# A change to a kernel

A Trainium2 kernel in Tile. Each change is traced through the code before it is run; then its result is given, and at the end why.

## The inputs

From the reference program:

~~~python
D_MODEL = 1024
BATCH = 1
SEQ = 256
DEPTH = 1
N_MEM = 256
EPS = 1e-6
NEG = -1e30
A_HEADS = 16
A_HEAD_DIM = 64
A_WIDTH = A_HEADS * A_HEAD_DIM
MOBA_BLOCK = 256
MOBA_TOPK = 3
MOBA_Q_CHUNK = 32
ROPE_THETA = 10000.0
B_HEADS = 8
B_KEY_DIM = 128
B_VAL_DIM = D_MODEL // B_HEADS
B_KEY_WIDTH = B_HEADS * B_KEY_DIM
B_VAL_WIDTH = B_HEADS * B_VAL_DIM
HGRN_CHUNK = 64
X_HEADS = 4
X_HEAD_DIM = D_MODEL // X_HEADS
FFN_HIDDEN = ((8 * D_MODEL + 3 * 256 - 1) // (3 * 256)) * 256
IN_WIDTHS = (A_WIDTH, A_WIDTH, A_WIDTH, B_KEY_WIDTH, B_KEY_WIDTH, B_VAL_WIDTH, B_VAL_WIDTH, D_MODEL, D_MODEL)
IN_WIDTH = A_WIDTH * 3 + B_KEY_WIDTH * 2 + B_VAL_WIDTH * 2 + D_MODEL * 2
kernel_name = "hybrid_moba_hgrn2_griffin_merge"
_drawn_inputs = setup_inputs
def setup_inputs(seed: int = 0) -> dict:
    key = jax.random.key(seed)
    ks = jax.random.split(key, 24)
    f32 = jnp.float32
    def w(k, shape, fan_in):
        return jax.random.normal(k, shape, f32) * (fan_in ** -0.5)
    def gain(k, shape):
        return 1.0 + 0.02 * jax.random.normal(k, shape, f32)
    x = jax.random.normal(ks[0], (BATCH, SEQ, D_MODEL), f32)
    mem = jax.random.normal(ks[1], (BATCH, N_MEM, D_MODEL), f32)
    offs = jax.random.randint(ks[2], (BATCH, 1), 0, 1024, dtype=jnp.int32)
    positions = offs + jnp.arange(SEQ, dtype=jnp.int32)[None, :]
    return {
        "x": x,
        "mem": mem,
        "positions": positions,
        "norm_mix_g": gain(ks[3], (DEPTH, D_MODEL)),
        "w_in": w(ks[4], (DEPTH, D_MODEL, IN_WIDTH), D_MODEL),
        "hgrn_lb_logits": 0.5 * jax.random.normal(ks[5], (DEPTH + 1, B_KEY_WIDTH), f32),
        "hgrn_norm_g": gain(ks[6], (DEPTH, B_VAL_WIDTH)),
        "w_br_attn": w(ks[7], (DEPTH, A_WIDTH, D_MODEL), A_WIDTH),
        "w_br_hgrn": w(ks[8], (DEPTH, B_VAL_WIDTH, D_MODEL), B_VAL_WIDTH),
        "w_out": w(ks[9], (DEPTH, D_MODEL, D_MODEL), D_MODEL),
        "norm_x_g": gain(ks[10], (DEPTH, D_MODEL)),
        "norm_mem_g": gain(ks[11], (DEPTH, D_MODEL)),
        "wq_x": w(ks[12], (DEPTH, D_MODEL, D_MODEL), D_MODEL),
        "wkv_x": w(ks[13], (DEPTH, D_MODEL, 2 * D_MODEL), D_MODEL),
        "wo_x": w(ks[14], (DEPTH, D_MODEL, D_MODEL), D_MODEL),
        "norm_ffn_g": gain(ks[15], (DEPTH, D_MODEL)),
        "w_ffn_in": w(ks[16], (DEPTH, D_MODEL, 2 * FFN_HIDDEN), D_MODEL),
        "w_ffn_out": w(ks[17], (DEPTH, FFN_HIDDEN, D_MODEL), FFN_HIDDEN),
        "final_norm_g": gain(ks[18], (D_MODEL,)),
    }
def setup_inputs(seed=0):
    import zlib
    import numpy as np
    out = dict(_drawn_inputs(seed))
    spreads = {}
    factors = {'norm_mix_g': 5.455,
     'hgrn_lb_logits': 2.782,
     'hgrn_norm_g': 7.919,
     'norm_x_g': 8.0,
     'norm_mem_g': 8.0,
     'norm_ffn_g': 17.293,
     'final_norm_g': 8.442}
    for name, (base, spread) in spreads.items():
        noise = np.random.default_rng([zlib.crc32(name.encode()), seed]).standard_normal(out[name].shape)
        drawn = base * np.exp(spread * noise) if base else spread * noise
        out[name] = __import__('jax').numpy.asarray(drawn.astype(out[name].dtype))
    for name, factor in factors.items():
        out[name] = (out[name] * factor).astype(out[name].dtype)
    return out
~~~

## The kernel

This version passes the check below. Parts that the changes do not touch are left out, as marked.

~~~python
import itertools
from contextlib import ExitStack
import numpy as np
import concourse.bass as bass
import concourse.bacc as bacc
import concourse.tile as tile
from concourse import mybir
from concourse.bass_utils import run_bass_kernel_spmd
F32 = mybir.dt.float32
F32R = mybir.dt.float32r
I32 = mybir.dt.int32
AF = mybir.ActivationFunctionType
ALU = mybir.AluOpType
AX = mybir.AxisListType
PSUM = bass.MemoryType.PSUM
S, D, NK = 256, 1024, 8
AH, HD = 16, 64
BH = 8
XH, XD = 4, 256
FH = 2816
NF = FH // 128
EPS = 1e-6
# ... lines 23 to 29 stand in the diff
TWO_PI = 6.283185307179586
RND = 12582912.0
C_ID, C_MA, C_IF = 0, 128, 512
C_W = 544
V_MIX, V_X, V_MEM, V_FFN, V_HG, V_L0, V_L1 = (8 * i for i in range(7))
def plan():
    order = []
    def tgroup(name, base):
        return [("T", name, base + c * 512, kh) for c in range(2) for kh in range(2)]
    order += [("T", "w_in", 4096 + c * 512, kh) for kh in range(2) for c in range(2)]
    order += [("F", "w_in", 3 * 1024 + c * 256) for c in range(4)]
    for base in (5, 2, 0, 1, 6):
        order += tgroup("w_in", base * 1024)
    order += tgroup("w_in", 8 * 1024) + tgroup("w_in", 7 * 1024)
# ... lines 44 to 76 left out
SPACING = 9
TURNS = {6: (0,), 10: (1,), 12: (2,), 19: (3,), 21: (4,), 28: (5,), 30: (6,), 38: (7,), 41: (8,)}
MIDWAY = {45: (9,)}
def lay(ws):
    out = np.empty((len(ORDER), 128, 2048), np.float32)
    for i, u in enumerate(ORDER):
        if u[0] == "F":
            w = ws[u[1]][:, u[2]:u[2] + 256]
            out[i].reshape(128, 8, 256)[...] = w.reshape(8, 128, 256).transpose(1, 0, 2)
        elif u[0] == "T":
            w = ws[u[1]][u[3] * 512:(u[3] + 1) * 512, u[2]:u[2] + 512]
# ... lines 88 to 93 stand in the diff
            o = out[i].reshape(128, 4, 512)
            for m in range(2):
                w = ws["w_ffn_in"][u[2] * 512:(u[2] + 1) * 512, m * FH + u[1] * 256:m * FH + (u[1] + 1) * 256]
                o[:, :, m * 256:(m + 1) * 256] = w.reshape(4, 128, 256).transpose(1, 0, 2)
        else:
            w = ws["w_ffn_out"][u[1] * 256:(u[1] + 1) * 256]
            out[i].reshape(128, 2, 1024)[...] = w.reshape(2, 128, 1024).transpose(1, 0, 2)
    return out
def constants():
    c = np.zeros((128, C_W), np.float32)
    c[:, C_ID:C_ID + 128] = np.eye(128)
# ... lines 105 to 112 left out
    for i, (L, lo, hi) in enumerate(((1, 0, 1), (2, 0, 2), (4, 2, 4), (4, 0, 2), (8, 0, 8), (16, 8, 16), (16, 0, 8))):
        m[:, i] = (p // (2 * L) == t // L) & (p % (2 * L) >= lo) & (p % (2 * L) < hi)
    return c, m.reshape(128, 448)
# ... lines 116 to 119 left out
def build(tc, A, out):
    nc = tc.nc
    V, SC, G, PE, SY = nc.vector, nc.scalar, nc.gpsimd, nc.tensor, nc.sync
    with ExitStack() as ctx:
        def pool(name, bufs, **k):
            return ctx.enter_context(tc.tile_pool(name=name, bufs=bufs, **k))
        cp = pool("cp", 1)
        wr, wh, wl = pool("wr", 3), pool("wh", 3), pool("wl", 3)
        bp = pool("bp", 1)
        ta, tb, pt = pool("ta", 7), pool("tb", 2), pool("pt", 2)
# ... lines 130 to 133 left out
        def big(tag, name, shape=(128, 8, 256), dt=F32):
            return bp.tile(list(shape), dt, name=name, tag=tag)
        def t2(name, shape=(128, 512)):
            return ta.tile(list(shape), F32, name=name, tag="ta")
        def t2b(name, shape=(128, 512)):
            return tb.tile(list(shape), F32, name=name, tag="tb")
        def small(name, shape):
            return sp.tile([128] + list(shape), F32, name=name)
        def piece(ap, a):
            flat = ap.rearrange("p c -> (p c)")
            return flat[128 * a.start:128 * a.stop].rearrange("(p c) -> p c", p=128)
        def bank(name, shape=(128, 512)):
            return sm.tile(list(shape), F32, name=name, tag="sm")
        cst = cp.tile([128, C_IF], F32, name="cst")
        gv = cp.tile([128, 90], F32, name="gv")
        lm = cp.tile([128, 448], I32, name="lm")
        ifq, posi = gv[:, 56:88], gv[:, 88:90].bitcast(I32)
        nhalf = cp.tile([128, 4], F32, name="nhalf")
        ident = cst[:, C_ID:C_ID + 128]
        H = big("B0", "H", (128, 2, 1024))
        ones = cp.tile([128, 1], F32, name="ones")
        V.memset(nhalf, -0.5)
        V.memset(ones, 1.0)
        ready = {}
        made, at = [0], [0]
        def prep(tags=None, raw=None):
            i = made[0]
            made[0] += 1
            first = i < 2
            if raw is None:
                raw = wr.tile([128, 2048], F32, name="raw", tag="raw")
            if tags is None:
                hi = wh.tile([128, 2048], F32R, name="hi", tag="hi")
                lo = wl.tile([128, 2048], F32R, name="lo", tag="lo")
            else:
                hi = big(tags[0], "hix", (128, 2048), F32R)
                lo = big(tags[1], "lox", (128, 2048), F32R)
# ... lines 171 to 197 stand in the diff
            todo = list(later)
            later.clear()
            for f in todo:
                f()
            for g in list(bg):
                if next(g, 0) == 0:
                    bg.remove(g)
        def start(g):
            bg.append(g)
# ... lines 207 to 221 stand in the diff
            u = t2("ku", (128, 256))
            SC.activation(u, ps[:, 1], AF.Copy)
            V.tensor_tensor(dst, ps[:, 0], u, op=ALU.add)
        def gemm_f(X2, evict):
            w = by_k(nxt(), 8)
            for m in range(2):
                a = slice(m * 128, (m + 1) * 128)
                ps = mm.tile([128, 2, 256], F32, name="psf", tag="mm")
                for k in range(8):
                    PE.matmul(ps, w[0][:, k, a], X2[:, :, k], start=k == 0, stop=False)
# ... lines 232 to 242 stand in the diff
            for kh in range(2):
                w = by_k(nxt(), 4)
                for t in range(2):
                    t_part(pss[t], w, X, t, kh)
                    if between:
                        between.pop(0)()
                    if kh == 1:
                        evict(t, pss[t])
                tick()
        def split(src, hi, lo, scale=None):
            if scale is None:
                SC.activation(hi, src, AF.Copy)
                V.tensor_tensor(lo, src, hi.bitcast(F32), op=ALU.subtract)
            else:
                SC.activation(hi, src, AF.Copy, scale=scale)
                V.scalar_tensor_tensor(lo, src, scale, hi.bitcast(F32), op0=ALU.mult, op1=ALU.subtract)
        def rstd_of(ssq, name, n=2, mult=1.0 / D, eps=EPS):
            v = small("v_", [n])
            V.tensor_scalar(v, ssq, mult, eps, op0=ALU.mult, op1=ALU.add)
            r = cp.tile([128, n], F32, name="r_" + name)
            G.tensor_tensor(r, v, nhalf[:, :n], op=ALU.pow)
            return r
        def rows_of(r, name, tag):
            b = bank("rb")
            for t in range(2):
                PE.transpose(b[:, t * 128:(t + 1) * 128], r[:, t:t + 1].to_broadcast([128, 128]), ident)
            o = cp.tile([128, 256], F32, name="rows_" + name, tag=tag)
            SC.activation(o, b[:, :256], AF.Copy)
            return o
        def square(raw, c):
            a = slice(2 * c, 2 * c + 2)
            SC.activation(raw[:, a], raw[:, a], AF.Square)
            if c % 2 == 1:
                b = slice(2 * c - 2, 2 * c)
                V.tensor_tensor(raw[:, a], raw[:, a], raw[:, b], op=ALU.add)
        def feature_sum(raw):
            V.tensor_tensor(raw[:, 2:4], raw[:, 2:4], raw[:, 6:8], op=ALU.add)
            V.tensor_tensor(raw[:, 2], raw[:, 2], raw[:, 3], op=ALU.add)
        def feature_rstd(raw, name):
            ps = bank("ssq", (128, 2))
            for t in range(2):
                PE.matmul(ps[:, t:t + 1], raw[:, 2, t * 128:(t + 1) * 128], ones, start=True, stop=True)
            return rstd_of(ps, name)
        XX = big("P2", "XX", (128, 2, 8, 256), F32R)
        Xh, Xl = XX[:, 0], XX[:, 1]
        X = (Xh, Xl)
# ... lines 289 to 324 stand in the diff
            posf = small("posf", [2])
            G.tensor_copy(posf, posi)
            q = cp.tile([128, 7, 2, 32], F32, name="rt")
            ang, m, mh, ml, r, t, u = (q[:, i] for i in range(7))
            for i in range(2):
                G.tensor_scalar(ang[:, i], ifq, posf[:, i:i + 1], None, op0=ALU.mult)
            def rnd(o, src, c):
                G.tensor_scalar(o, src, c, None, op0=ALU.mult)
                G.tensor_scalar(o, o, RND, None, op0=ALU.add)
                G.tensor_scalar(o, o, RND, None, op0=ALU.subtract)
# ... lines 335 to 340 left out
            G.tensor_tensor(ml, m, mh, op=ALU.subtract)
            yield 1
            acc(r, mh, -D1, ang)
            acc(r, ml, -D1, r)
            yield 1
# ... lines 346 to 349 left out
            yield 1
# ... lines 351 to 357 left out
            yield 1
# ... lines 359 to 363 left out
            for _ in range(4):
                yield 1
            tc.keep_in_program_order(SC.activation(m, r, AF.Sin))
            tc.keep_in_program_order(SC.activation(mh, t, AF.Sin))
# ... lines 368 to 376 left out
        next(rt)
        next(rt)
        lbt = cp.tile([128, 8], F32, name="lbt")
        oml = cp.tile([128, 8], F32, name="oml")
        l0, l1 = gv[:, V_L0:V_L0 + 8], gv[:, V_L1:V_L1 + 8]
        lx, le = (cp.tile([128, n], F32, name=z) for z, n in (("lx", 8), ("le", 16)))
        V.tensor_tensor(lx, l0, l1, op=ALU.max)
        V.tensor_tensor(le[:, 0:8], l0, lx, op=ALU.subtract)
        V.tensor_tensor(le[:, 8:16], l1, lx, op=ALU.subtract)
        SC.activation(le, le, AF.Exp)
# ... lines 387 to 392 left out
        QP, KS = QK[:, 0], QK[:, 1]
        QQ = big("B6", "QQ", (128, 16, 192))
        gate_a = cp.tile([128, 8], F32, name="gate_a")
        gate_b = cp.tile([128, 8], F32, name="gate_b")
        V.tensor_scalar(gate_a, oml, 0.5, None, op0=ALU.mult)
        V.tensor_tensor(gate_b, lbt, gate_a, op=ALU.add)
        v4 = "p h (a b) -> p (h a) b"
        def turned(th, c, use):
            def turn():
                for b in range(2):
                    bk = bank("fT_", (128, 2, 256))
                    for j in range(2):
                        for t in range(2):
                            PE.transpose(bk[:, j, t * 128:(t + 1) * 128],
# ... lines 407 to 409 left out
        def ev_f(c):
            th = {}
            def use(h0, bk):
                for j in range(2):
                    h = h0 + j
                    dst = fT[:, 2 * h:2 * h + 2].rearrange("p a b -> p (a b)")
                    if j == 0:
                        SC.activation(dst, bk[:, j], AF.Identity, scale=gate_a[:, h:h + 1], bias=gate_b[:, h:h + 1])
# ... lines 418 to 420 left out
                a = slice(2 * h0, 2 * h0 + 4)
                SC.activation(KS[:, a], fT[:, a], AF.Copy, scale=-1.0, bias=1.0)
            def ev(t, ps):
                th[t] = t2("fth")
                SC.activation(th[t], ps, AF.Tanh, scale=r_half[:, t:t + 1])
# ... lines 426 to 428 left out
        def ev_q(c):
            def ev(m, ps):
                a = slice(4 * c + 2 * m, 4 * c + 2 * m + 2)
                u = t2b("qu", (128, 256))
                halves(u, ps)
                V.tensor_tensor(u, u, rows_x, op=ALU.mult)
                q = QQ[:, a, 64:192]
                SC.activation(q, u.rearrange("p (a b) -> p a b", a=2), AF.Silu)
                V.tensor_tensor(QP[:, a], q, fT[:, a], op=ALU.mult)
                odd = QP[:, a].rearrange("p a (b c) -> p a b c", c=2)[:, :, :, 1]
                SC.activation(QQ[:, a, 0:64], odd, AF.Copy)
# ... lines 440 to 466 stand in the diff
            SC.activation(junk[:, t], H[:, t], AF.Square, accum_out=ssqx[:, t:t + 1])
        r_x = rstd_of(ssqx, "x")
        next(rt)
        next(rt)
        r_half = cp.tile([128, 2], F32, name="r_half")
        V.tensor_scalar(r_half, r_x, 0.5, None, op0=ALU.mult)
        ev = ev_f(0)
        for t in range(2):
            ev(t, pss[0][t])
        tick()
        w = by_k(nxt(), 4)
        ev = ev_f(1)
        for t in range(2):
            t_part(pss[1][t], w, X, t, 1)
            ev(t, pss[1][t])
# ... lines 482 to 487 left out
        Tt = big("B14", "Tt", (128, 2048))
# ... lines 489 to 498 left out
        def level_one(g, bs):
            for b in bs:
                a0 = 8 * g + 2 * b
                ps = bank("l1", (128, 2, 192))
                for j in range(2):
                    PE.matmul(ps[:, j], KS[:, a0 + j], QQ[:, a0 + j], start=True, stop=True)
                V.tensor_tensor(at3[:, a0:a0 + 2], ps[:, :, 64:192], bc(ident, 2, 1), op=ALU.mult)
                _, up = blocks(at3[:, a0:a0 + 2], 1)
                V.copy_predicated(up[:, :, :, 0], bc(lm[:, 0:64], 2, 1), ps[:, :, 0:64])
        def widen(g, L, parts="qkt"):
            ga = slice(8 * g, 8 * g + 8)
            T1 = tview(L, g).rearrange("p a (i w) -> p a i w", w=2)
            T0, Tq = T1[:, :, :, 0], T1[:, :, :, 1]
            if L < 64:
                _, qs = blocks(QP[:, ga], L)
                kf, _ = blocks(KS[:, ga], L)
# ... lines 515 to 528 left out
        def pair_queries(g, L):
            ga = slice(8 * g, 8 * g + 8)
            n = 32 // L
            mv = [QQ[:, ga, 64 * i:64 * i + 64] for i in range(3)]
            SC.activation(mv[0].rearrange("p a (i j) -> p a i j", j=L), blocks(QP[:, ga], L)[1], AF.Copy)
            widen(g, L, "qt")
            wide = blocks(QP[:, ga], 2 * L)[1]
            SC.activation(mv[1].rearrange("p a (i j) -> p a i j", j=2 * L), wide, AF.Copy)
# ... lines 537 to 539 left out
        def pair_levels(g, L, bs):
            for b in bs:
                a0 = 8 * g + 2 * b
                ps = bank("lp", (128, 2, 192))
                for j in range(2):
                    PE.matmul(ps[:, j], KS[:, a0 + j], QQ[:, a0 + j], start=True, stop=True)
# ... lines 546 to 551 left out
        def level(g, M):
            ga = slice(8 * g, 8 * g + 8)
            if M == 32:
                ps = bank("lv", (128, 8, 32))
                for j in range(8):
                    for w in range(2):
                        r = slice(64 * w, 64 * w + 32)
                        PE.matmul(ps[r, j], KS[:, 8 * g + j, r],
                                  QP[:, 8 * g + j, 64 * w + 32:64 * w + 64], start=True, stop=True)
                for w in range(2):
                    r = slice(64 * w, 64 * w + 32)
                    V.tensor_copy(at3[r, ga, 64 * w + 32:64 * w + 64], ps[r])
            elif M == 64:
                ps = bank("lv", (128, 8, 64))
                for j in range(8):
                    PE.matmul(ps[0:64, j], KS[:, 8 * g + j, 0:64], QP[:, 8 * g + j, 64:128],
                              start=True, stop=True)
                V.tensor_copy(at3[0:64, ga, 64:128], ps[0:64])
            else:
                ps = bank("lv", (128, 4, 128))
                for j in range(4):
                    PE.matmul(ps[:, j], KS[:, 8 * g + 2 * j], QP[:, 8 * g + 2 * j + 1],
                              start=True, stop=True)
                SC.activation(AT[:, 16 + 4 * g:20 + 4 * g], ps, AF.Copy)
        def hgrn():
            yield 1
            for g in range(2):
                level_one(g, (0, 1))
                yield 1
# ... lines 581 to 583 left out
                yield 1
            for L in (2, 8):
                for g in range(2):
                    pair_levels(g, L, (0, 1))
                    yield 1
# ... lines 589 to 593 left out
                    yield 1
            for M in (32, 64, 128):
                for g in range(2):
# ... lines 597 to 599 left out
                    yield 1
        def hgrn_out(obh, obl):
            for g in range(2):
                for t in range(2):
                    ps = bank("ho", (128, 4, 128))
                    for j in range(4):
                        h = 4 * g + j
                        a = slice(h * 128, (h + 1) * 128)
                        if t == 0:
                            PE.matmul(ps[:, j], AT[:, 2 * h], Vb[:, 0, a], start=True, stop=True)
                        else:
                            PE.matmul(ps[:, j], AT[:, 16 + h], Vb[:, 0, a], start=True, stop=False)
                            PE.matmul(ps[:, j], AT[:, 2 * h + 1], Vb[:, 1, a], start=False, stop=True)
                    on = t2b("hon", (128, 4, 128))
                    SC.activation(on, ps, AF.Copy)
# ... lines 615 to 617 left out
                    V.tensor_reduce(ssq, sq, axis=AX.X, op=ALU.add)
                    V.tensor_scalar(v, ssq, 1.0 / 128.0, 128.0 * EPS, op0=ALU.mult, op1=ALU.add)
                    G.tensor_tensor(r, v, nhalf, op=ALU.pow)
                    a = slice(g * 512, (g + 1) * 512)
# ... lines 622 to 624 left out
                    yield 1
            for b in range(4):
                ps = bank("hT", (128, 2, 256))
                for j in range(2):
                    h = 2 * b + j
                    for t in range(2):
                        PE.transpose(ps[:, j, t * 128:(t + 1) * 128], sog[:, t, h * 128:(h + 1) * 128], ident)
                for j in range(2):
                    h = 2 * b + j
                    split(ps[:, j], obh[:, h], obl[:, h], gv[:, V_HG + h:V_HG + h + 1])
                yield 1
        where = {u: i for i, u in enumerate(ORDER)}
        scr = {}
        def block(q, name):
            i, kh = {"11": (1, 0), "21": (1, 1), "12": (0, 0), "22": (0, 1)}[name]
            return A["w"][where["I", q + i, kh]]
        def block_sums():
            def add(t, q, name):
                tc.keep_in_program_order(G.dma_start(t, block(q, name), accum_op=ALU.add, max_dma_last_dim=8192))
# ... lines 644 to 646 left out
            for g, q in enumerate(DOUBLES):
# ... lines 648 to 650 left out
                at_step(i, lambda t=t3, q=q: tc.keep_in_program_order(SY.dma_start(t, block(q, "22"))))
                at_step(i + 6, lambda t=t1, q=q: tc.keep_in_program_order(SY.dma_start(t, block(q, "11"))))
                at_step(i + 4, lambda t=t3, q=q: add(t, q, "12"))
                at_step(i + 10, lambda t=t1, q=q: add(t, q, "12"))
                at_step(i + 8, lambda t=t2_, t3=t3: tc.keep_in_program_order(SY.dma_start(t, t3)))
                at_step(i + 12, lambda t=t2_, q=q: add(t, q, "11"))
                if g == 0:
                    t4 = dr.tile([128, 2048], F32, name="t4")
                    scr[q]["P4"] = t4
                    at_step(i + 16, lambda t=t4, t2_=t2_: tc.keep_in_program_order(SY.dma_start(t, t2_)))
                    at_step(i + 20, lambda t=t4, q=q: add(t, q, "21"))
            for i in range(max(steps) + 1):
                for f in steps.get(i, ()):
                    f()
                yield 1
# ... lines 666 to 672 left out
        next(hg)
        start(hg)
        def ev_v(dst, c, r):
            def ev(t, ps):
                SC.activation(dst[:, t, c * 512:(c + 1) * 512], ps, AF.Copy, scale=r[:, t:t + 1])
            return ev
        Vb = big("B7", "Vb", (128, 2, 1024))
        for c in range(2):
            gemm_t(X, ev_v(Vb, c, r_x))
        va = big("B4", "va", (128, 2, 1024))
        for c in range(2):
            gemm_t(X, ev_v(va, c, r_x))
        drain(rt)
# ... lines 686 to 708 left out
        def duo(hp):
# ... lines 710 to 715 left out
            for ps in ss:
                p = t2("ap", (128, 384))
                mx, nm, sums = small("amx", [2]), small("anm", [2]), small("asum", [2])
# ... lines 719 to 732 left out
            for p in pr:
                pT = bank("aT", (128, 384))
                for i in range(3):
                    a = slice(i * 128, (i + 1) * 128)
                    PE.transpose(pT[:, a], p[:, a], ident)
                q = pt.tile([128, 384], F32, name="pT", tag="pt")
                SC.activation(q, pT, AF.Copy)
                pts.append(q)
            yield 1
            po = bank("ao", (128, 256))
            for t in range(2):
                for e, (r, q) in enumerate(zip(rows, pts)):
                    h = 2 * hp + e
                    PE.matmul(po[r, t * 128:256], va[:, t, h * 64:(h + 1) * 64], q[:, 256 * t:256 + 128 * t],
                              start=t == 0, stop=t == 1, skip_group_check=True)
            split(po, oah[:, hp], oal[:, hp])
        def attention():
            yield 1
            live = []
            made = 0
            for i in range(AH):
                for g in list(live):
                    if next(g, 0) == 0:
                        live.remove(g)
                if made < AH // 2 and i % 3 != 2:
                    g = duo(made)
                    next(g)
                    live.append(g)
                    made += 1
                yield 1
            assert made == AH // 2 and not live
# ... lines 764 to 767 left out
        def ev_og(c):
            def ev(t, ps):
                th = t2("oth")
                xs = t2b("oxs")
                SC.activation(th, ps, AF.Tanh, scale=r_half[:, t:t + 1])
                SC.activation(xs, ps, AF.Copy, scale=r_half[:, t:t + 1])
# ... lines 774 to 776 left out
        for c in range(2):
            gemm_t(X, ev_og(c))
# ... lines 779 to 782 left out
        tbt = big("B14", "tbt", (128, 2, 1024))
        def ev_g(dst, c):
            def ev(t, ps):
                SC.activation(dst[:, t, c * 512:(c + 1) * 512], ps, AF.Tanh, scale=r_half[:, t:t + 1])
# ... lines 787 to 792 left out
        def ev_ya(c):
            def ev(t, ps):
                a = slice(c * 512, (c + 1) * 512)
# ... lines 796 to 798 left out
                def turn():
                    bk = bank("mT", (128, 4, 128))
                    for j in range(4):
                        PE.transpose(bk[:, j], d[:, j * 128:(j + 1) * 128], ident)
                    ks, ts = slice(4 * c, 4 * c + 4), slice(t * 128, (t + 1) * 128)
# ... lines 804 to 807 left out
        for c in range(2):
            gemm_t(X, ev_g(tbt, c))
        tat = big("B7", "tat", (128, 2, 1024))
        for c in range(2):
            gemm_t(X, ev_g(tat, c))
        drain(ho)
# ... lines 814 to 817 left out
        drain(ag)
        mraw = big("B11", "mraw")
        SY.dma_start(mraw, A["mT"])
        M2 = big("P0", "M2", (128, 2, 8, 256), F32R)
        Mh, Ml = M2[:, 0], M2[:, 1]
        def memory():
            raw = mraw
            yield 1
            yield 1
            for k in range(8):
                split(raw[:, k], Mh[:, k], Ml[:, k], gv[:, V_MEM + k:V_MEM + k + 1])
                if k % 2 == 1:
                    square(raw, k // 2)
                if k in (2, 5, 7):
                    yield 1
            feature_sum(raw)
            yield 1
            mem["r"] = feature_rstd(raw, "m")
            yield 1
# ... lines 837 to 845 left out
        ssq1 = cp.tile([128, 2, 2], F32, name="ssq1")
        ssq2 = cp.tile([128, 2, 2], F32, name="ssq2")
        def add_h(t, c, ps, scale, ssq):
            d = H[:, t, c * 512:(c + 1) * 512]
            if scale is None:
                V.tensor_tensor(d, ps, d, op=ALU.add)
            else:
                V.scalar_tensor_tensor(d, ps, scale, d, op0=ALU.mult, op1=ALU.add)
            j = t2b("hjunk")
# ... lines 855 to 862 left out
        def turn_h1(b):
            ps = bank("h1T", (128, 2, 256))
            for j in range(2):
                for t in range(2):
                    k = 2 * b + j
                    PE.transpose(ps[:, j, t * 128:(t + 1) * 128], H[:, t, k * 128:(k + 1) * 128], ident)
            for j in range(2):
                k = 2 * b + j
                split(ps[:, j], h1h[:, k], h1l[:, k], gv[:, V_X + k:V_X + k + 1])
        def h1_work():
            yield 1
            yield 1
            turn_h1(0)
            turn_h1(1)
            yield 1
            yield 1
            turn_h1(2)
            turn_h1(3)
            one["r16"] = cp.tile([128, 2], F32, name="r16")
# ... lines 882 to 887 left out
        drain(mg)
# ... lines 889 to 892 left out
        def ev_sum(dh, dl, c):
            def ev(m, ps):
                t = t2b("kx", (128, 256))
                halves(t, ps)
                d = 2 * c + m
                SC.activation(dh[:, d], t, AF.Copy)
                G.tensor_tensor(dl[:, d], t, dh[:, d].bitcast(F32), op=ALU.subtract)
# ... lines 900 to 903 left out
        vxl = big("B14", "vxl", (128, 2, 1024), F32R)
        pp = big("P2", "pp", (128, 2, 4, 2, 256), F32R)
        ph, pl = pp[:, 0], pp[:, 1]
        def ev_vx(c):
            def ev(t, ps):
                a = slice(c * 512, (c + 1) * 512)
# ... lines 910 to 912 left out
        drain(h1g)
        def scores(x):
            ps = bank("xs", (128, 2, 256))
            for t in range(2):
                a = slice(t * 128, (t + 1) * 128)
                for i in range(2):
                    k = 2 * x + i
                    mm3t(ps[:, t], qxh[:, k, a], qxl[:, k, a], kxh[:, k], kxl[:, k], i == 0, i == 1)
            mx, s = small("xmx", [2]), small("xsum", [2])
            p = t2("xp", (128, 2, 256))
            for t in range(2):
                V.tensor_tensor_reduce(out=p[:, t], in0=ps[:, t], in1=mem["rows"], op0=ALU.mult, op1=ALU.max,
                                       scale=1.0, scalar=-3e38, accum_out=mx[:, t:t + 1])
            V.scalar_tensor_tensor(mx, mx, -1.0, one["r16"], op0=ALU.mult, op1=ALU.mult)
            for t in range(2):
                SC.activation(p[:, t], p[:, t], AF.Exp, scale=one["r16"][:, t:t + 1], bias=mx[:, t:t + 1],
# ... lines 929 to 932 left out
            yield 1
            yield 1
            pT = bank("xT", (128, 2, 256))
            for m in range(2):
                for t in range(2):
                    PE.transpose(pT[:, m, t * 128:(t + 1) * 128], p[:, t, m * 128:(m + 1) * 128], ident)
            split(pT, ph[:, x], pl[:, x])
        sg = []
        for c in range(4):
# ... lines 942 to 944 left out
            later.append(lambda g=g: (next(g), start(g)))
# ... lines 946 to 948 left out
        def pv(x):
            po = bank("xo", (128, 2, 256))
            for i in range(2):
                a = slice(x * 256 + i * 128, x * 256 + (i + 1) * 128)
                for m in range(2):
                    mm3(po[:, i], vxh[:, m, a], vxl[:, m, a], ph[:, x, m], pl[:, x, m], m == 0, m == 1)
            split(po, oxh[:, 2 * x:2 * x + 2], oxl[:, 2 * x:2 * x + 2])
        for x in range(XH):
            for g in sg[:x + 2]:
                drain(g)
# ... lines 959 to 968 stand in the diff
        gfin = gf[:, 0:1024]
        SY.dma_start(gfin, A["gfin"].to_broadcast([128, 1024]))
        H2 = big("P2", "H2", (128, 2, 8, 256), F32R)
        h2h, h2l = H2[:, 0], H2[:, 1]
        drain(bs)
        px = big("P1", "px", (128, 4096), F32R)
        made_u, pair, blk = [0], {}, {}
        homes = itertools.cycle(("B12", "B6"))
        raws = itertools.chain((None,) * 6 + ("B6", None, "B12", None), itertools.cycle(("B10", "B11", None, None, None)))
        PAIRS = [None, None, None, "px", ("B7", "B14"), ("B10", "B11")]
        def halve(raw, n):
            def pin(z):
                if n in PINNED:
                    tc.keep_in_program_order(z)
            tags = PAIRS[n] if n < 6 else PAIRS[n % 4 + 2 if n % 4 == 1 else 0]
            if tags == "px":
                hi, lo = px[:, 0:2048], px[:, 2048:4096]
            elif tags:
                hi, lo = (big(tag, name, (128, 2048), F32R) for tag, name in zip(tags, ("hix", "lox")))
            else:
                hi = wh.tile([128, 2048], F32R, name="hi", tag="hi")
                lo = wl.tile([128, 2048], F32R, name="lo", tag="lo")
            for c in range(2):
                a = slice(c * 1024, (c + 1) * 1024)
                pin(SC.activation(hi[:, a], raw[:, a], AF.Copy))
            pieces = 2 if n < 2 else 1
            w = 2048 // pieces
            for c in range(pieces):
                a = slice(c * w, (c + 1) * w)
                pin(V.tensor_tensor(lo[:, a], raw[:, a], hi[:, a].bitcast(F32), op=ALU.subtract))
            return hi, lo
        def fetch(src):
            tag = next(raws)
            raw = wr.tile([128, 2048], F32, name="raw", tag="raw") if tag is None else big(tag, "rawx", (128, 2048))
            SY.dma_start(raw, src)
            return raw
        def operand(q, name):
            if name == "P2" and q != DOUBLES[0]:
                blk[q] = big(next(homes), "b21", (128, 2048))
                tc.keep_in_program_order(SY.dma_start(blk[q], block(q, "21")))
# ... lines 1009 to 1013 left out
        def prep_u(upto):
            while made_u[0] <= min(upto, len(units) - 1):
# ... lines 1016 to 1018 left out
                raw = operand(u[1], u[2]) if u[0] == "P" else fetch(A["w"][where[u]])
                pair[n] = halve(raw, n)
                if u[0] == "P" and u[1] in blk and u[2] == "P2":
                    G.dma_start(raw, scr[u[1]]["P6"], accum_op=ALU.add)
        def wo_part(ps, t, c, kh):
            t_part(ps, wo[2 * c + kh], (oxh, oxl), t, kh)
        ssq2 = cp.tile([128, 4], F32, name="ssq2")
        v2 = cp.tile([128, 2], F32, name="v2")
        r2 = cp.tile([128, 2], F32, name="r2")
        h2g = {}
        def add_h2(t, c, ps):
            d = H[:, t, c * 512:(c + 1) * 512]
            V.tensor_tensor(d, ps, d, op=ALU.add)
            SC.activation(t2b("hjunk"), d, AF.Square, scale=1.0 / 32.0, accum_out=ssq2[:, 2 * t + c:2 * t + c + 1])
        def rstd_h2(t):
# ... lines 1034 to 1037 left out
            for c in range(2):
                n = t2("hn")
                SC.activation(n, H[:, t, c * 512:(c + 1) * 512], AF.Copy, scale=r2[:, t:t + 1])
                hn.append(n)
            return hn
        def turn_h2(t, hn):
            for c in range(2):
                ks, ts = slice(4 * c, 4 * c + 4), slice(t * 128, (t + 1) * 128)
                bk = bank("h2T", (128, 4, 128))
                for j in range(4):
                    PE.transpose(bk[:, j], hn[c][:, j * 128:(j + 1) * 128], ident)
                g = t2("h2g", (128, 4, 128))
                V.tensor_tensor(g, bk, bc(gv[:, V_FFN + 4 * c:V_FFN + 4 * c + 4], 128, 2), op=ALU.mult)
                SC.activation(h2h[:, ks, ts], g, AF.Copy)
                V.tensor_tensor(h2l[:, ks, ts], g, h2h[:, ks, ts].bitcast(F32), op=ALU.subtract)
                h2g[t, c] = g
        hn0 = None
        for t in range(2):
            for c in range(2):
# ... lines 1057 to 1059 left out
                for kh in range(2):
                    wo_part(ps, t, c, kh)
# ... lines 1062 to 1068 left out
        def gate(o, t, sign=1.0):
            ps = psi.pop((o, t))
            g = t2b("fg", (128, 256))
            SC.activation(g, ps[:, 0:256], AF.Silu, scale=sign)
# ... lines 1073 to 1078 left out
        def turn_hid(o):
            bk = mm.tile([128, 2, 256], F32, name="hidT", tag="mm")
            u = hm.pop(o)
            for t in range(2):
                for j in range(2):
                    PE.transpose(bk[:, j, t * 128:(t + 1) * 128], u[:, t, j * 128:(j + 1) * 128], ident)
            z = o // 2 % 2
            if z not in hids:
                hids[z] = big(("B7", "B14")[z], "hids", (128, 2, 2, 2, 256), F32R)
# ... lines 1088 to 1090 left out
        def out_part(o, w, t, c, home=None, u=0, v=512):
            if home is None and (t, c) not in acc:
                acc[t, c] = bank("acc")
            ps = home or acc[t, c]
            ts, cs = slice(t * 128, (t + 1) * 128), slice(c * 512 + u, c * 512 + v)
            for k in range(2):
                hh, hl = hid[o][:, 0, k], hid[o][:, 1, k]
                mm3t(ps, hh[:, ts], hl[:, ts], w[0][:, k, cs], w[1][:, k, cs],
                     (o == 0 or home is not None) and k == 0, k == 1 and o >= NF // 2 - (2 if t and c else 1))
        def ffn_in(n, t):
            _, o, kh = units[n]
            if kh == 0:
                psi[o, t] = mm.tile([128, 512], F32, name="psi", tag="mm")
            t_part(psi[o, t], by_k(pair[n], 4), X2, t, kh)
            if kh == 1:
                gate(o, t)
        SS = big("P0", "SS", (128, 2, 4, 4, 128), F32R)
        def token_sums():
            a11, a12, a21, a22 = (h2g[t, c] for t in range(2) for c in range(2))
            def put(i, g):
                SC.activation(SS[:, 0, i], g, AF.Copy)
                V.tensor_tensor(SS[:, 1, i], g, SS[:, 0, i].bitcast(F32), op=ALU.subtract)
            V.tensor_tensor(a22, a22, a21, op=ALU.subtract)
            s2 = t2("s2", (128, 4, 128))
            V.scalar_tensor_tensor(s2, a22, -1.0, a11, op0=ALU.mult, op1=ALU.subtract)
            put(1, s2)
            yield
            V.tensor_tensor(a21, a11, a21, op=ALU.subtract)
            put(2, a21)
            put(0, a22)
            V.scalar_tensor_tensor(a12, s2, -1.0, a12, op0=ALU.mult, op1=ALU.subtract)
            put(3, a12)
        def tokens(name):
            if name in ("P1", "P2", "P4"):
                t, kh = {"P1": (0, 0), "P2": (0, 1), "P4": (1, 1)}[name]
                return [[z[:, 4 * kh + k, t * 128:(t + 1) * 128] for k in range(4)] for z in X2]
            i = {"P5": 0, "P6": 1, "P7": 2, "P3": 3}[name]
            return [[SS[:, z, i, k] for k in range(4)] for z in range(2)]
        def product(ps, name, w, first):
            xh, xl = tokens(name)
            for k in range(4):
                for i, (x, z) in enumerate(((xh, w[0]), (xh, w[1]), (xl, w[0]))):
                    PE.matmul(ps, x[k], z[:, k], start=first and k == 0 and i == 0, stop=k == 3 and i == 2,
                              skip_group_check=not first)
        bank_of, kept = {}, {}
        def keep(key, ps, home):
            SC.activation(home, ps, AF.Copy)
            kept[key] = home
        def whole(q, t, ps, key):
            c = t2("fc")
            if key == "4":
                V.scalar_tensor_tensor(c, ps, -1.0, kept.pop(key), op0=ALU.mult, op1=ALU.subtract)
# ... lines 1143 to 1146 left out
        def ffn_product(n):
            _, q, name = units[n]
            w = by_k(pair[n], 4)
            key = {"P1": "A", "P6": "A", "P5": "A", "P3": "A", "P2": "B", "P7": "F", "P4": "F"}[name]
            first = name in ("P1", "P2", "P7")
            if first:
                bank_of[key] = mm.tile([128, 512], F32, name="pq" + key, tag="mm")
            ps = bank_of[key]
            product(ps, name, w, first)
# ... lines 1156 to 1173 left out
                    out_part(units[n][1], w, t, c)
                if t == 0:
                    for o in MIDWAY.get(n, ()):
                        turn_hid(o)
        prep_u(4)
        ffn_product(0)
        prep_u(5)
        ffn_product(1)
        turn_h2(1, hn1)
        prep_u(6)
        sums = token_sums()
# ... lines 1185 to 1191 stand in the diff
        for n in range(4, len(units) - 2):
            if n != 6:
                prep_u(max(n + 3, min(n + 4, 9)))
            for o in TURNS.get(n, ()):
                turn_hid(o)
            prep_u(n + 3)
            u = units[n]
            if u[0] == "I":
                for t in range(2):
                    ffn_in(n, t)
            elif u[0] == "P":
# ... lines 1203 to 1215 left out
        ends = [mm.tile([128, 256], F32, name="end", tag="mm") for _ in range(2)]
        for i in range(2):
            out_part(n, wb, 1, 1, ends[i], 256 * i, 256 * i + 256)
        ssq3 = cp.tile([128, 5], F32, name="ssq3")
        hg3 = {i: big(tag, "hg3", (128, 512)) for tag, i in zip(("B10", "B11", "B12"), ((0, 0), (0, 1), (1, 0)))}
        v3 = cp.tile([128, 3], F32, name="v3")
        rs = [cp.tile([128, 1], F32, name="r_f%d" % t) for t in range(2)]
        def add_out(ps, t, u, w):
            d = H[:, t, u:w]
            V.tensor_tensor(d, ps, d, op=ALU.add)
        def mean_part(i, t, u, w):
            SC.activation(t2b("hjunk")[:, :w - u], H[:, t, u:w], AF.Square, scale=1.0 / 32.0,
                          accum_out=ssq3[:, i:i + 1])
        def gain(t, c):
            a = slice(c * 512, (c + 1) * 512)
            G.tensor_tensor(hg3[t, c], H[:, t, a], gfin[:, a], op=ALU.mult)
        def power(t, i):
            G.tensor_tensor(rs[t], v3[:, i:i + 1], nhalf[:, :1], op=ALU.pow)
        def send(eng, t, u, w):
            eng.dma_start(out[t * 128:(t + 1) * 128, u:w], H[:, t, u:w])
        E = mybir.EngineType
        with tc.manual_schedule(engines={E.Activation, E.DVE, E.Pool, E.SP}):
# ... lines 1238 to 1246 left out
            SC.activation(H[:, 0, 0:512], hg3[0, 0], AF.Copy, scale=rs[0])
            send(SY, 0, 0, 512)
# ... lines 1249 to 1254 left out
            V.tensor_scalar(H[:, 0, 512:1024], hg3[0, 1], rs[0], None, op0=ALU.mult)
            send(SY, 0, 512, 1024)
# ... lines 1257 to 1259 left out
            SC.activation(H[:, 1, 0:512], hg3[1, 0], AF.Copy, scale=rs[1])
            send(SC, 1, 0, 512)
            for i in range(2):
                a = slice(512 + 256 * i, 768 + 256 * i)
                V.scalar_tensor_tensor(H[:, 1, a], H[:, 1, a], rs[1], gfin[:, a], op0=ALU.mult, op1=ALU.mult)
                send(SY, 1, a.start, a.stop)
def kernel(**inputs):
    a = {k: np.asarray(v) for k, v in inputs.items()}
    def cols(v):
        return v.reshape(8, 128).T
    def tokens(v):
        return np.ascontiguousarray(v[0].reshape(2, 128, D).transpose(1, 0, 2))
    def feats(v):
        return np.ascontiguousarray(v[0].T.reshape(8, 128, S).transpose(1, 0, 2))
    def by_piece(v):
        return np.concatenate([v[:, i:j].reshape(-1) for i, j in TOKENS]).reshape(128, 8 * S)
    ws = {k: a[k][0] for k in ("w_in", "w_br_attn", "w_br_hgrn", "w_out", "wq_x", "wkv_x", "wo_x",
                               "w_ffn_in", "w_ffn_out")}
    cst, lm = constants()
    lg = a["hgrn_lb_logits"]
    positions = np.ascontiguousarray(a["positions"][0].reshape(2, 128).T).astype(np.int32, copy=False)
    arrays = {
        "w": lay(ws),
        "xT": by_piece(feats(a["x"])),
        "x0g": np.ascontiguousarray(np.concatenate([feats(a["x"])[:, 0], cols(a["norm_mix_g"][0])], axis=1)),
        "xtok": tokens(a["x"]),
        "mT": feats(a["mem"]),
        "gv": np.ascontiguousarray(np.concatenate(
            [cols(a[k][0]) for k in ("norm_mix_g", "norm_x_g", "norm_mem_g", "norm_ffn_g", "hgrn_norm_g")]
            + [cols(lg[0]), cols(lg[1]), cst[:, C_IF:], positions.view(np.float32)], axis=1)),
        "gfin": np.ascontiguousarray(a["final_norm_g"].reshape(1, D)),
        "cst": np.ascontiguousarray(cst[:, :C_IF]),
# ... lines 1292 to 1297 left out
    with tile.TileContext(nc) as tc:
        with tc.manual_schedule(engines={mybir.EngineType.PE}):
            build(tc, aps, out)
    r = run_bass_kernel_spmd(nc, [arrays], core_ids=[0])
    return r.results[0]["out"].reshape(1, S, D)
~~~

## The check

Each version is built for the chip and then run in the instruction-level simulator with its race detector on. The run must end, and the outputs must be finite and agree with the reference within bounds. A version can fail by a data race, a semaphore race, a deadlock, NaN or inf, wrong values, a read of memory that it has not written, or a refusal by the build. The simulator fills memory that was never written with NaN and refuses most reads of bytes that still belong to an earlier tile. Tile gives a tile its slot at its first write; tiles of one tag take their slots in the order in which the code first writes them, while other ready work may be reordered; a deadlock over slots is found when the kernel is built.

## Change 1, to the kernel above

~~~diff
--- before.py
+++ after.py
@@ -23,7 +23,7 @@
 NEG = -1e30
 LEAD = 2
 TOKENS = ((0, 1), (1, 2), (2, 4), (4, 8))
-WARM = 15
+WARM = 17
 PIECES = (4, 2, 2)
 D1, D2, D3, D4 = 6434.0, -0.01824188232421875, -3.5660341382026672e-06, 2.549093241608853e-10
 C1, C2, C3 = 6.28125, 0.0019354820251464844, -1.748455600074497e-07
@@ -88,6 +88,8 @@
             if i < 3:
                 n = PIECES[i]
                 out[i].reshape(n, 128, 4 // n, 512)[...] = w.reshape(n, 4 // n, 128, 512).transpose(0, 2, 1, 3)
+                if i == 0:
+                    out[i].reshape(4, 2, 128, 256)[0] = w[:128].reshape(128, 2, 256).transpose(1, 0, 2)
             else:
                 out[i].reshape(128, 4, 512)[...] = w.reshape(4, 128, 512).transpose(1, 0, 2)
         elif u[0] == "I":
@@ -171,27 +173,21 @@
             pieces = 4 if first else 2
             n = 2048 // pieces
             sent = PIECES[i] if i < len(PIECES) else 1
-            for c in range(sent if 0 < i < len(PIECES) else 0):
+            for c in range(sent if i < len(PIECES) else 0):
                 a = slice(c * 2048 // sent, (c + 1) * 2048 // sent)
                 SY.dma_start(raw[:, a], piece(A["w"][i], a))
             if sent == 1:
                 SY.dma_start(raw, A["w"][i])
             for c in range(pieces):
                 a = slice(c * n, (c + 1) * n)
-                if i == 0:
-                    SY.dma_start(raw[:, a], piece(A["w"][i], a))
-                    yield
                 SC.activation(hi[:, a], raw[:, a], AF.Copy)
                 V.tensor_tensor(lo[:, a], raw[:, a], hi[:, a].bitcast(F32), op=ALU.subtract)
             ready[i] = (hi, lo)
-        def run(g):
-            for _ in g:
-                pass
         def nxt(lead=LEAD):
             i = at[0]
             at[0] += 1
             while made[0] <= min(i + lead, len(ORDER) - 1):
-                run(prep())
+                prep()
             return ready.pop(i)
         bg, later = [], []
         def tick():
@@ -207,15 +203,16 @@
         def drain(g):
             if g in bg:
                 bg.remove(g)
-            run(g)
+            for _ in g:
+                pass
         def mm3(ps, lh, ll, rh, rl, first, last):
             PE.matmul(ps, lh, rh, start=first, stop=False)
             PE.matmul(ps, lh, rl, start=False, stop=False)
             PE.matmul(ps, ll, rh, start=False, stop=last)
-        def mm3t(ps, xh, xl, h, l, first, last):
-            PE.matmul(ps, xh, h, start=first, stop=False)
-            PE.matmul(ps, xh, l, start=False, stop=False)
-            PE.matmul(ps, xl, h, start=False, stop=last)
+        def mm3t(ps, xh, xl, h, l, first, last, **how):
+            PE.matmul(ps, xh, h, start=first, stop=False, **how)
+            PE.matmul(ps, xh, l, start=False, stop=False, **how)
+            PE.matmul(ps, xl, h, start=False, stop=last, **how)
         def by_k(w, k):
             return tuple(t.rearrange("p (k c) -> p k c", k=k) for t in w)
         def halves(dst, ps):
@@ -232,11 +229,11 @@
                     PE.matmul(ps[:, 0], w[1][:, k, a], X2[:, 0, k], start=False, stop=k == 7)
                 evict(m, ps)
             tick()
-        def t_part(ps, w, X, t, kh):
+        def t_part(ps, w, X, t, kh, **how):
             a = slice(t * 128, (t + 1) * 128)
             for k in range(4):
                 kk = kh * 4 + k
-                mm3t(ps, X[0][:, kk, a], X[1][:, kk, a], w[0][:, k], w[1][:, k], kk == 0, kk == 7)
+                mm3t(ps, X[0][:, kk, a], X[1][:, kk, a], w[0][:, k], w[1][:, k], kk == 0, kk == 7, **how)
         def gemm_t(X, evict, between=()):
             between = list(between)
             pss = [mm.tile([128, 512], F32, name="pst", tag="mm") for _ in range(2)]
@@ -289,36 +286,63 @@
         xraw = big("P1", "xraw")
         x0g = big("B4", "x0g", (128, 264))
         SC.dma_start(x0g, A["x0g"])
-        zero, still = t2b("zero", (128, 256)), tb.tile([128, 256], F32R, name="still", tag="tb")
-        V.memset(zero, 0.0)
-        V.tensor_copy(still, zero)
+        still = nc.const_aps.tensor(1.0, (128, 256), mybir.dt.bfloat16)
         warm = bank("warm", (128, 256))
         for _ in range(WARM):
             PE.matmul(warm, still[:, :128], still, start=True, stop=True)
-        opening = [prep(), prep(raw=big("B14", "raw1", (128, 2048)))]
-        def part_x(k):
-            g1, xk = x0g[:, 256 + k:257 + k], xraw[:, k] if k else x0g[:, 0:256]
-            if k:
-                SC.activation(Xh[:, k], xk, AF.Copy, scale=g1)
-            else:
-                V.tensor_scalar(Xh[:, k], xk, g1, None, op0=ALU.mult)
-            V.scalar_tensor_tensor(Xl[:, k], xk, g1, Xh[:, k].bitcast(F32), op0=ALU.mult, op1=ALU.subtract)
+        warm_act = cp.tile([128, 1], F32, name="warm_act")
+        SC.activation(warm_act, ones, AF.Exp)
         def take_x(eng, a, b):
             eng.dma_start(xraw[:, a:b].rearrange("p k c -> p (k c)"), piece(A["xT"], slice(256 * a, 256 * b)))
-        warm_act = cp.tile([128, 1], F32, name="warm_act")
-        SC.activation(warm_act, ones, AF.Exp)
-        for piece_x in TOKENS[1:3]:
-            take_x(SC, *piece_x)
-        SC.dma_start(gv, A["gv"])
-        for k in range(4):
-            next(opening[0])
-            part_x(k)
-        run(opening[0])
-        run(opening[1])
-        for piece_x in TOKENS[3:]:
-            take_x(SY, *piece_x)
+        def x_hi(k, vector=False):
+            g1, xk = x0g[:, 256 + k:257 + k], xraw[:, k] if k else x0g[:, 0:256]
+            if vector:
+                return V.tensor_scalar(Xh[:, k], xk, g1, None, op0=ALU.mult)
+            return SC.activation(Xh[:, k], xk, AF.Copy, scale=g1)
+        def x_lo(k):
+            g1, xk = x0g[:, 256 + k:257 + k], xraw[:, k] if k else x0g[:, 0:256]
+            return V.scalar_tensor_tensor(Xl[:, k], xk, g1, Xh[:, k].bitcast(F32), op0=ALU.mult, op1=ALU.subtract)
+        w0 = [pool.tile([128, 2048], t, name=n, tag=n) for pool, t, n in ((wr, F32, "raw"), (wh, F32R, "hi"), (wl, F32R, "lo"))]
+        made[0] = 1
+        ready[0] = w0[1:]
+        cuts = [slice(0, 256), slice(256, 512)] + [slice(512 * k, 512 * k + 512) for k in range(1, 4)]
+        def w_in(a):
+            SY.dma_start(w0[0][:, a], piece(A["w"][0], a))
+        def w_hi(a):
+            return SC.activation(w0[1][:, a], w0[0][:, a], AF.Copy)
+        def w_lo(a):
+            return V.tensor_tensor(w0[2][:, a], w0[0][:, a], w0[1][:, a].bitcast(F32), op=ALU.subtract)
+        take_x(SC, 1, 2)
+        for a in cuts[:3]:
+            w_in(a)
+        take_x(SY, 2, 4)
+        for a in cuts[3:]:
+            w_in(a)
+        pin = tc.keep_in_program_order
+        pin(x_hi(0, True))
+        pin(x_lo(0))
+        pin(w_hi(cuts[0]))
+        pin(w_hi(cuts[1]))
+        pin(x_hi(1, True))
+        pin(x_lo(1))
+        pin(w_hi(cuts[2]))
+        pin(w_lo(cuts[0]))
+        pin(w_lo(cuts[1]))
+        for k in (2, 3):
+            pin(x_hi(k))
+            pin(x_lo(k))
+            pin(w_hi(cuts[k + 1]))
+            pin(w_lo(cuts[k]))
+        pin(w_lo(cuts[4]))
+        prep(raw=big("B14", "raw1", (128, 2048)))
+        take_x(SY, 4, 8)
+        prep()
+        SY.dma_start(H, A["xtok"])
+        SY.dma_start(gv, A["gv"])
+        SY.dma_start(cst, A["cst"])
         for k in range(4, 8):
-            part_x(k)
+            x_hi(k)
+            x_lo(k)
         Ct = cp.tile([128, 2, 64], F32, name="Ct")
         St = cp.tile([128, 2, 64], F32, name="St")
         def rope_tables():
@@ -440,27 +464,27 @@
             return ev
         ws = [by_k(ready.pop(i), 4) for i in range(2)]
         at[0] = 2
-        run(prep())
-        run(prep())
-        SY.dma_start(cst, A["cst"])
-        SY.dma_start(H, A["xtok"])
-        run(prep())
+        prep()
+        prep()
         SY.dma_start(lm, A["lm"])
         pss = [[mm.tile([128, 512], F32, name="psg", tag="mm") for _ in range(2)] for _ in range(2)]
         for i in range(9):
             if i < 8:
                 c, k = i // 4, i % 4
                 for z in (Xh, Xl):
-                    for t in range(2):
-                        PE.matmul(pss[c][t], z[:, k, t * 128:(t + 1) * 128], ws[c][0][:, k],
-                                  start=z is Xh and k == 0, stop=False)
+                    for a in (slice(0, 256), slice(256, 512)) if i == 0 and z is Xh else (slice(0, 512),):
+                        for t in range(2):
+                            PE.matmul(pss[c][t][:, a], z[:, k, t * 128:(t + 1) * 128], ws[c][0][:, k, a],
+                                      start=z is Xh and k == 0 and a.start == 0, stop=False,
+                                      skip_group_check=c == 0)
             if i > 0:
                 c, k = (i - 1) // 4, (i - 1) % 4
                 for t in range(2):
-                    PE.matmul(pss[c][t], Xh[:, k, t * 128:(t + 1) * 128], ws[c][1][:, k], start=False, stop=False)
+                    PE.matmul(pss[c][t], Xh[:, k, t * 128:(t + 1) * 128], ws[c][1][:, k], start=False, stop=False,
+                              skip_group_check=c == 0)
         w = by_k(nxt(), 4)
         for t in range(2):
-            t_part(pss[0][t], w, X, t, 1)
+            t_part(pss[0][t], w, X, t, 1, skip_group_check=True)
         ssqx = small("ssqx", [2])
         junk = big("P1", "junk", (128, 2, 1024))
         for t in range(2):
@@ -959,10 +983,10 @@
             pv(x)
         i0 = at[0]
         while made[0] < i0 + 2:
-            run(prep())
+            prep()
         for tags in (("B10", "B11"), ("B12", "B6")):
             if made[0] < i0 + 4:
-                run(prep(tags))
+                prep(tags)
         wo = [by_k(ready.pop(i0 + i), 4) for i in range(4)]
         at[0] += 4
         gf = big("B4", "gf", (128, 2048))
@@ -1185,7 +1209,7 @@
         ffn_in(2, 0)
         next(sums)
         ffn_in(3, 0)
-        run(sums)
+        drain(sums)
         for n in (2, 3):
             ffn_in(n, 1)
         prep_u(7)
~~~

### Trace

1. Hunks in order.
 - `WARM` 15 to 17: more matmuls into `warm`, a bank of tag `sm`.
 - `lay`: for unit 0 the first k-block in DRAM is re-laid as two 128x256 pieces.
 - `prep`: becomes a plain function; the per-piece DMA and `yield` for `i == 0` go; `run` is removed.
 - `drain` inlines the loop; `mm3t` and `t_part` take `**how`.
 - Opening: `still` becomes a bf16 constant AP; unit 0 is built by hand from `w0` (tags `raw`, `hi`, `lo`); `pin` orders ACT and DVE work; the DMAs of `gv`, `cst`, `H` move.
 - Matmul loop: the first Xh pass is cut into column halves, with `skip_group_check`.
 - Tail: `run(prep())` becomes `prep()`, `run(sums)` becomes `drain(sums)`.

2. Does the host layout match the device cuts? Unit 0 is `("T","w_in",4096,0)`, so `w` is 512x512. With `n = 4` the general line writes four pieces of 128x512, 65536 floats each. The new line views the same 262144 floats as (4,2,128,256) and fills entry 0 with `w[:128].reshape(128,2,256).transpose(1,0,2)`, which is (2,128,256): half h, row p, column 256h+c. On the device, `piece(ap, slice(0,256))` takes flat 0:32768 as 128x256, which is half 0. `slice(256,512)` takes 32768:65536, half 1. Cut 2 is `slice(512,1024)`, flat 65536:131072, the second k-block as 128x512. The last is `slice(1536,2048)`, ending at 262144. Every byte matches.

3. Is every column of unit 0 written before it is read? `cuts` has five entries: 0:256, 256:512, 512:1024, 1024:1536, 1536:2048. `w_in` runs for `cuts[:3]` and `cuts[3:]`. `w_hi` runs for 0, 1, 2, then in the k loop for `cuts[3]` and `cuts[4]`. `w_lo` runs for 0, 1, then `cuts[2]`, `cuts[3]`, and finally `cuts[4]`. All five have all three, each after its producer in program order, so Tile has a RAW edge for each. `ready[0] = w0[1:]` is a list of the hi and lo tiles; `by_k` iterates it and returns a tuple. Both are F32R, as `prep` makes them.

4. Does the x side still cover k = 0..7? x0 and its gains come from `x0g`. Column 1 comes by `take_x(SC,1,2)`, 2..3 by `take_x(SY,2,4)`, 4..7 by `take_x(SY,4,8)`. These are exactly the groups in `TOKENS`, so `piece` offsets 256a to 256b fit `by_piece`. `xraw[:, 0]` is never written, and `xk` avoids it for k = 0. `x_hi` and `x_lo` run for 0, 1, 2, 3 pinned and 4..7 after. DVE's `tensor_scalar` and ACT's Copy with a [128,1] scale are the operations the old `part_x` issued; only k = 1 changes engine.

5. Can the pins form a cycle? ACT order: w_hi0, w_hi1, w_hi2, x_hi2, w_hi3, x_hi3, w_hi4. DVE order: x_hi0, x_lo0, x_hi1, x_lo1, w_lo0, w_lo1, x_lo2, w_lo2, x_lo3, w_lo3, w_lo4. The ACT entries need only DMAs. Each DVE entry needs ACT entries that precede it in the code: x_lo2 needs x_hi2, w_lo2 needs w_hi2, w_lo4 needs w_hi4. All edges point forward in program order, and the DMAs write free buffers. No wait points backward.

6. Slots of the 3-deep rings. `w0` is the first tile of `raw`, `hi` and `lo`. `prep(raw=...)` is unit 1 because `made[0] = 1`; it takes hi/lo tile 2 and B14. The next `prep()` is unit 2, raw tile 2 and hi/lo tile 3. Two more preps after `at[0] = 2` make units 3 and 4, whose hi/lo tiles need those of units 0 and 1 released. Their readers are in the later PE loop. Does that block? The conversions of units 3 and 4 are not pinned, and the loop's operands come from units 0 and 1, ready by then. The PE loop needs nothing from unit 3. It can run, release tile 1, then tile 2. The old code likewise had units 2, 3 and 4 ahead of this loop, so the number of tiles waiting is unchanged.

7. Unit 1 in `prep`: `sent = 2`, two DMAs of 1024 columns, four conversions of 512. Each conversion lies inside one DMA's range. Unit 2 likewise has `sent = 2`; unit 3 has 1. With no `yield` left the body executes on call, so every converted `run(prep())` does its work. `made[0]` is 1, 2, 3, then 5 at the loop; `nxt` pops 2 and then 3 as before.

8. Moved loads. `gv` is now loaded on SP before `rope_tables` and the lower-bound code; the printed earlier lines only make views of it. The opening's gains come from `x0g`. `cst` and `H` move earlier; `H` is the first printed tile of B0, and the transposes using `ident` come afterwards. Nothing reads them sooner than their DMA.

9. The constant operand. `nc.const_aps.tensor(1.0, (128, 256), bf16)` feeds both operands; shape 128x128 stationary and 128x256 moving, 256 fp32 outputs in one bank. Both operands are bf16, so no mixed type. The product is 128 everywhere, finite, and no printed line reads `warm`. Whether a bf16 1.0 is registered as a constant is not printed; it is an open builder question. The removed `zero` and `still` leave tag `tb` with fewer tiles only.

10. PSUM accumulation with halves. At i = 0, c = 0, k = 0, Xh: a = 0:256 with `start=True` for t = 0 and 1, then a = 256:512 with `start=False`. Would the second half add onto stale data? The Trainium skill's PSUM page states that a first matmul clears the bits of the whole 2 KiB bank for the written quadrants, and a later one without the flag overwrites where the bit is clear. M = 128 covers all four quadrants, so columns 256:512 have clear bits and are overwritten. Then Xl over 0:512 adds to both halves. t = 0 and t = 1 are separate `psg` banks, so neither start clears the other.
 At i = 1 the Xh x lo products of k = 0 add in; at i = 4 the c = 1 group starts at k = 0 in its own banks with full width. At i = 8 only the lo pass for c = 1, k = 3 runs. `t_part(pss[0][t], ..., 1)` covers kk = 4..7 with `kk == 0` false, so no second clear. The group check is skipped on every `pss[0]` matmul and on none of `pss[1]`, so tracking is not mixed. Matmuls complete in order, so the half starts precede the adds.

11. Remaining names. `mm3t` callers without keywords pass none. `z is Xh` compares the same objects. `drain(sums)`: `sums` is not in `bg`, so it is exhausted from its second part, as `run` did. The comprehension's `pool` is local to it, and the later inner `pin` is its own function. Calls of `run` in left-out lines cannot be seen; none is printed.

12. Weighing. Layout, coverage, slot order and the half-bank start all close. The riskiest new access is the 256:512 half written with `start=False`; it closes on the preceding 0:256 matmul with `start=True` clearing the whole bank. What remains is the unprinted bf16 constant. The forecast is a pass.

Verdict before the run: it passes the check (chance of passing: 88 in 100).

### Result

The version passed the check.

## Why change 1 passed

A near version read memory that it had not written, or went out of bounds:

~~~text
RuntimeError: Attempt to read data for sbuf tensor gv_93 (id: 7) accessed memory that's uninitialized
~~~

From that version to this one:

~~~diff
--- before.py
+++ after.py
@@ -337,4 +337,8 @@
         prep(raw=big("B14", "raw1", (128, 2048)))
         take_x(SY, 4, 8)
+        prep()
+        SY.dma_start(H, A["xtok"])
+        SY.dma_start(gv, A["gv"])
+        SY.dma_start(cst, A["cst"])
         for k in range(4, 8):
             x_hi(k)
@@ -461,8 +465,4 @@
         ws = [by_k(ready.pop(i), 4) for i in range(2)]
         at[0] = 2
-        prep()
-        SY.dma_start(H, A["xtok"])
-        SY.dma_start(gv, A["gv"])
-        SY.dma_start(cst, A["cst"])
         prep()
         prep()
~~~

The easiest place to break is the load of `gv`. The change removes `SC.dma_start(gv, A["gv"])` from the opening, while `posi` and `ifq` are views of `gv`. The code then runs `next(rt)` twice and takes `l0, l1` from `gv` for `V.tensor_tensor(lx, l0, l1, op=ALU.max)`. The first printed reader in the table generator is `G.tensor_copy(posf, posi)`. Here `SY.dma_start(gv, A["gv"])` stands before `def rope_tables()` and before those calls, so each reader has an earlier write to depend on.

The near version issued that same DMA only after `ws = [by_k(ready.pop(i), 4) for i in range(2)]`, later in the code than those readers. Its message says `gv_93` was read uninitialized. It names no instruction; likely the `posi` copy or the `l0`/`l1` maximum. The rule comes from the message: a load written after its reader cannot supply it.

The second risk is the half-width start. `start=z is Xh and k == 0 and a.start == 0` clears the bank's bits once per `pss[0]` tile, so columns 256 to 511 overwrite and are not cleared again. That rests on the PSUM page of the Trainium skill. A variant with a second start is not run.

On a chip. No chip run of this version is shown, and a pass in the simulator leaves that open.

The trace in hindsight. The forecast was right. Step 8 decided it: `gv` is loaded ahead of its readers, though the step named no particular reader. Step 10 closed the half-bank start correctly. Step 5 is false where it says "Each DVE entry needs ACT entries that precede it": of the eleven pinned DVE entries, x_hi0, x_lo0, x_hi1 and x_lo1 need none, only DMAs or DVE results. Its finding of no cycle stands. The pass settles the open doubt of step 9, whether the bf16 constant is available, and that of step 11, whether left-out code on the executed path still calls `run`.

To carry over. When a change moves an input's DMA later or to another queue, list every view of that tile and find the first read, in code order, of the bytes that the DMA writes, generator bodies started by `next` included; the DMA must stand before it.
